# A change to a kernel

A Trainium2 kernel in raw Bass. Each change is traced through the code before it is run; then its result is given, and at the end why.

## The inputs

From the reference program:

~~~python
D_MODEL = 1024
BATCH = 1
SEQ = 256
DEPTH = 1
MIX_WIDTH = D_MODEL
ATT_HEADS = 8
ATT_HEAD_DIM = 64
ATT_W = ATT_HEADS * ATT_HEAD_DIM
ROPE_DIM = ATT_HEAD_DIM // 4
ROPE_THETA = 500000.0
MOBA_BLOCK = 256
MOBA_TOPK = 3
Q_BLOCK = 64
MLSTM_HEADS = 4
MLSTM_QK_DIM = 64
MLSTM_V_DIM = 128
ML_QK_W = MLSTM_HEADS * MLSTM_QK_DIM
ML_V_W = MLSTM_HEADS * MLSTM_V_DIM
MLSTM_CHUNK = 64
D_FF = 4 * D_MODEL
EPS = 1e-6
IN_SPLITS = (ATT_W, ATT_W, ATT_W, ML_QK_W, ML_QK_W, ML_V_W, ML_V_W, MLSTM_HEADS, MLSTM_HEADS)
IN_WIDTH = 3 * ATT_W + 2 * ML_QK_W + 2 * ML_V_W + 2 * MLSTM_HEADS
DEPTH_2 = 2
ATTN_HEADS = 4
HEAD_DIM = 64
ATTN_W = ATTN_HEADS * 2 * HEAD_DIM
ROT_DIM = HEAD_DIM // 4
Q_BLOCK_2 = 128
CONV_W = 512
CONV_K = 31
D_FF_2 = ((int(math.ceil(8 * D_MODEL / 3)) + 255) // 256) * 256
N_BRANCH = 2
Q_OFF = 0
K_OFF = Q_OFF + ATTN_W
V_OFF = K_OFF + ATTN_W
C_OFF = V_OFF + ATTN_W
G_OFF = C_OFF + 2 * CONV_W
N_IN = G_OFF + N_BRANCH * D_MODEL
N_MOD = 6
def setup_inputs(seed=0):
    out = dict(first_inputs(seed))
    for name, value in second_inputs(seed + 1).items():
        if name != "x":
            out[name + "_2"] = value
    return out
def setup_inputs(seed=0):
    import zlib
    import numpy as np
    out = dict(_drawn_inputs(seed))
    spreads = {}
    factors = {'b_igate': 28.357,
     'g_mlstm_out': 3.505,
     'g_mix_post': 3.405,
     'g_mlp_pre': 4.018,
     'g_mlp_post': 4.231,
     'ada_b_2': 3.423,
     'norm1_g_2': 8.0,
     'lambda_q1_2': 6.925,
     'lambda_k1_2': 5.012,
     'subln_g_2': 38.71,
     'dw_conv_b_2': 25.402,
     'conv_ln_g_2': 45.947,
     'conv_ln_b_2': 43.769,
     'norm2_g_2': 8.0,
     'final_g_2': 32.152,
     'lambda_q2_2': 2.698}
    for name, (base, spread) in spreads.items():
        noise = np.random.default_rng([zlib.crc32(name.encode()), seed]).standard_normal(out[name].shape)
        drawn = base * np.exp(spread * noise) if base else spread * noise
        out[name] = __import__('jax').numpy.asarray(drawn.astype(out[name].dtype))
    for name, factor in factors.items():
        out[name] = (out[name] * factor).astype(out[name].dtype)
    return out
~~~

## The kernel

This version passes the check below. Parts that the changes do not touch are left out, as marked.

~~~python
from contextlib import ExitStack
import numpy as np
import concourse.bass as bass
from concourse import mybir
F32 = mybir.dt.float32
F32R = mybir.dt.float32r
I32 = mybir.dt.int32
ALU = mybir.AluOpType
ACT = mybir.ActivationFunctionType
AX = mybir.AxisListType
P = 128
S = 256
TT = S // P
D = 1024
KD = D // P
GF = 512
GT = GF // P
CK = 4
RING = 3
LEAD = 2
EPS = 1e-6
EPS_SUB = 1e-5
QK = 64
# ... lines 24 to 28 left out
UNITS = 8
TAPS = 31
MH = 4
LAYERS = 2
MODS = 48
ADA_GROUPS = MODS // GT
ADA_K = 2
# ... lines 36 to 41 left out
C_ID, C_ROT, C_ONE = 0, P, 2 * P
C_ADD, C_MUL, C_FREQ = 3 * P, 6 * P, 9 * P
C_ALL = 9 * P + 1
def constants():
# ... lines 46 to 48 left out
    half = QK // 8
# ... lines 50 to 70 left out
    def __call__(self, name, by=1):
# ... lines 72 to 75 left out
class Own:
    def __init__(self, eng, sem, steps):
        self.eng, self.sem, self.steps, self.n, self.last = eng, sem, steps, Tally(), None
# ... lines 79 to 85 left out
def plan(t):
    chunks, groups = [], {}
    def group(name, w, cols, tiles, start=0):
        _, ids = groups.setdefault(name, (len(groups), []))
        for k in range(start, tiles, CK):
            nk = min(CK, tiles - k)
            rows = w[k * P:(k + nk) * P, :]
# ... lines 93 to 122 left out
    return chunks, groups
def two_blocks(nc, t, consts, out):
    chunks, groups = plan(t)
    NCH = len(chunks)
    first = {name: ids[0] for name, (_, ids) in groups.items()}
    at0 = [first[("in", 2)] + 1, groups[("out", 0)][1][1], groups[("out", 1)][1][1]] + [first[("up", 1)] + 1 + 3 * i for i in range(5)]
    at0 += [first[("down", 0)] + i for i in (2, 5, 9, 13)]
    b = first[(0, "conv", 0)]
    at1 = [b + i for i in (3, 6, 9, 12, 16, 19, 22, 26, 29, 33, 36, 39)]
    ada_at = {c: (l, q) for l, at in enumerate((at0, at1)) for q, c in enumerate(at)}
    ada_work = {}
    for c, (l, q) in ada_at.items():
        for k in range(KD):
# ... lines 136 to 142 stand in the diff
        name = "lo_done_p" if c in by_pool else "lo_done_v"
        made[name] += 1
        low_done.append((name, made[name]))
    pack, srcs = {}, [
        ("g_mix_pre", t["g_mix_pre"][0], KD), ("g_mlstm", t["g_mlstm_out"][0], MH), ("g_mix_post", t["g_mix_post"][0], KD),
        ("g_mlp_pre", t["g_mlp_pre"][0], KD), ("g_mlp_post", t["g_mlp_post"][0], KD), ("c", t["c_2"][0], KD),
        ("final", t["final_g_2"], KD)]
    for l in range(LAYERS):
        srcs += [(("norm1", l), t["norm1_g_2"][l], KD), (("norm2", l), t["norm2_g_2"][l], KD), (("subln", l), t["subln_g_2"][l], 1),
                 (("convb", l), t["dw_conv_b_2"][l], GT), (("lng", l), t["conv_ln_g_2"][l], GT), (("lnb", l), t["conv_ln_b_2"][l], GT)]
    NROW = 0
# ... lines 154 to 160 stand in the diff
        count[c % RING] += 16 * len(parts)
        landed.append(count[c % RING])
    with ExitStack() as ctx:
        def sb(name, shape, dt=F32, on=ctx):
            return on.enter_context(nc.sbuf_tensor(name, shape, dt))
# ... lines 166 to 168 left out
        def sem(name):
            if name not in sems:
                sems[name] = nc.alloc_semaphore(name)
            return sems[name]
# ... lines 173 to 180 left out
        cst = sb("cst", [P, C_ALL])
        x = sb("x", [P, KD, S])
        act_hi = sb("act_hi", [P, KD, S], F32R)
        act_lo = sb("act_lo", [P, KD, S], F32R)
# ... lines 185 to 195 left out
        nlam = sb("nlam", [P, LAYERS])
        mixA = ExitStack()
        qk1 = sb("qk1", [P, KD, S], on=mixA)
        v1 = sb("v1", [P, TT, GF], on=mixA)
        early = ExitStack()
        xin = sb("xin", [P, TT, D], on=early)
# ... lines 202 to 207 left out
        att_hi = sb("att_hi", [P, 4, S], F32R, on=att)
        att_lo = sb("att_lo", [P, 4, S], F32R, on=att)
# ... lines 210 to 215 left out
        pA = sb("pA", [P, 2, 3 * P], on=mixA)
# ... lines 217 to 220 left out
        rows = sb("rows", [P, P], on=mixA)
# ... lines 222 to 225 left out
        lams = sb("lams", [1, 16], on=mixA)
# ... lines 227 to 233 left out
        cu = sb("cu", [P, GT, S + TAPS - 1], on=mixB)
        cacc = sb("cacc", [P, GT, S], on=mixB)
        csq = sb("csq", [P, GT, S], on=mixB)
# ... lines 237 to 251 left out
        ident = cst[:, C_ID:C_ID + P]
        rot = cst[:, C_ROT:C_ROT + P]
        ones = cst[:, C_ONE:C_ONE + P]
        def pcols(name):
            at, _, tiles = pack[name]
            return parT[:, at:at + tiles]
        def banks(name):
            g = groups[name][0]
            return mm[:, 2 * (g % 2):2 * (g % 2) + 2, :]
        def tile_of(src, f):
            return src[:, f // 2, (f % 2) * S:(f % 2) * S + S]
        def freed(name):
            g = groups[name][0]
# ... lines 265 to 271 stand in the diff
            return sorted(groups[(l, "out", 0)][1] + groups[(l, "out", 1)][1])
# ... lines 273 to 281 stand in the diff
                if c >= RING:
                    name, value = low_done[c - RING]
                    sp.wait_ge(sem(name), value)
                for at, w, src in parts:
                    sp.dma_start(raw[:, c % RING, 0:nk, at:at + w], src).then_inc(sem(f"raw_loaded{c % RING}"), 16)
            for i in range(4):
                sp.wait_ge(sem("out_ready"), i + 1)
                kh, tt = i // TT, i % TT
                f = slice(kh * GF, kh * GF + GF)
                sp.dma_start(out[0, tt * P:tt * P + P, f], outt[:, tt, f]).then_inc(sem("stored"), 16)
            sp.wait_ge(sem("stored"), 64)
        @block.tensor
        def _(pe):
            n = Tally()
            def bank(i):
                used = n.seen(f"bank{i}")
                n(f"bank{i}")
                if used:
                    pe.wait_ge(sem(f"bank{i}_free"), used)
                return pa if i == "a" else pv[i]
            def full(ins, i):
                ins.then_inc(sem(f"bank{i}_full"), 1)
            def wait(name, by=1):
                pe.wait_ge(sem(name), n(name, by))
# ... lines 306 to 314 left out
            def chunk(name, j, a_hi, a_lo, token_major=False, ready=None, per=1):
                g, ids = groups[name]
                c = ids[j]
                nk = chunks[c][0]
                if j == 0 and g >= 2:
                    pe.wait_ge(sem(f"group_free{g % 2}"), g // 2)
                pe.wait_ge(sem(low_done[c][0]), low_done[c][1])
                w_hi, w_lo = hi[:, c % RING], lo[:, c % RING]
                b0 = 2 * (g % 2)
                for kk in range(nk):
                    k = CK * j + kk
                    if ready and k % per == 0:
                        wait(ready)
                    ends = j == len(ids) - 1 and kk == nk - 1
                    if token_major:
                        for tt in range(TT):
                            tok = slice(tt * P, tt * P + P)
                            for i, (a, w) in enumerate(((a_hi, w_hi), (a_lo, w_hi), (a_hi, w_lo))):
                                ins = pe.matmul(mm[:, b0 + tt, :], a[:, k, tok], w[:, kk, :], start=(k == 0 and i == 0),
                                                stop=(ends and i == 2), skip_group_check=True)
                    elif not (name in ahead_of_norm and j == len(ids) - 1):
                        ins = tile_products(b0, c % RING, kk, k, range(GT), a_hi, a_lo, ends)
                if name in ahead_of_norm and j == len(ids) - 1:
                    for pair in range(2):
                        for kk in range(nk):
                            ins = tile_products(b0, c % RING, kk, CK * j + kk, (2 * pair, 2 * pair + 1), a_hi, a_lo, kk == nk - 1)
                        if pair == 0:
                            ins.then_inc(sem("half_done"), 1)
                ins.then_inc(sem("mm_done"), 1)
                if c in ada_at:
                    wait("ada_ready")
                    i = n.seen("ada_ready") - 1
                    full(pe.matmul(bank(2)[:], ones, ada_acc[:, i % 2, :], start=True, stop=True), 2)
            def product(name, a_hi, a_lo, **kw):
                for j in range(len(groups[name][1])):
                    chunk(name, j, a_hi, a_lo, **kw)
            def sum_squares():
                bank("a")
                for pair in range(KD // 2):
                    wait("sq_ready")
# ... lines 355 to 362 stand in the diff
                        full(pe.matmul(bank(i)[:], rot, qk[:, k:k + 2, :], start=True, stop=True), i)
            def scores(qk, u):
                b = bank(0)
                r = slice(QK * (u % 2), QK * (u % 2) + QK)
                q, k = qk[r, u // 2, :], qk[r, 4 + u // 2, :]
# ... lines 368 to 370 left out
            def turn(p):
                wait("probs_ready")
                b = bank(1)
# ... lines 374 to 377 left out
            def apply_v(pt, v, f0, width, r0, last):
                pe.wait_ge(sem("bank1_free"), turned.pop(0))
                b = bank(2) if r0 == 0 else pv[2]
                o = b[r0:r0 + width, :]
                pe.matmul(o[:, 0:S], v[:, 0, f0:f0 + width], pt[:, 0:S], start=True, stop=False, skip_group_check=True)
                ins = pe.matmul(o[:, P:S], v[:, 1, f0:f0 + width], pt[:, S:3 * P], start=False, stop=True, skip_group_check=True)
                if last:
                    full(ins, 2)
            def head_squares():
# ... lines 387 to 401 stand in the diff
            b = bank(2)
# ... lines 403 to 420 stand in the diff
                for k in range(KD):
# ... lines 422 to 439 stand in the diff
            b = bank(0)
            for tt in range(TT):
                ins = pe.transpose(b[:, 4 * tt:4 * tt + 4], gate[:, 5, tt * P:tt * P + P], ident[0:4, 0:4])
            full(ins, 0)
            for g in (3, 4, 5):
                pe.wait_ge(sem(freed(("in", g))[0]), freed(("in", g))[1])
            def m_scores(h):
                full(pe.matmul(bank(1)[:], ident[0:4, h:h + 1].to_broadcast([4, P]), gate[:, 2:4, :], start=True, stop=True), 1)
                b = bank(0)
                r = slice(QK * (h % 2), QK * (h % 2) + QK)
# ... lines 450 to 452 left out
            def m_sums(h):
                wait("mweights_ready")
                b = bank(2)
                w = pA[:, h % 2, :]
                f = slice(h * P, (h + 1) * P)
                pe.matmul(b[:, 0:S], mv[:, 0, f], w[:, 0:S], start=True, stop=False, skip_group_check=True)
                pe.matmul(b[:, P:S], mv[:, 1, f], w[:, S:3 * P], start=False, stop=True, skip_group_check=True)
                pe.matmul(b[:, S:2 * S], ones, w[:, 0:S], start=False, stop=False, skip_group_check=True)
# ... lines 461 to 472 stand in the diff
                chunk(("out", half), 1, act_hi, act_lo, ready=None if half else "act_ready")
            for _ in range(2):
                sum_squares()
            for g in range(8):
                product(("up", g), act_hi, act_lo, ready="act_ready" if g == 0 else None)
            product(("down", 0), u_hi, u_lo, ready="u_ready", per=4)
            product(("down", 1), u_hi, u_lo)
            for _ in range(2):
                sum_squares()
            for l in range(LAYERS):
                product((l, "in", 3), act_hi, act_lo, ready="act_ready")
                for g in (4, 0, 1):
                    product((l, "in", g), act_hi, act_lo)
                chunk((l, "in", 2), 0, act_hi, act_lo, token_major=True)
                for g in (0, 1):
                    pe.wait_ge(sem(freed((l, "in", g))[0]), freed((l, "in", g))[1])
# ... lines 489 to 492 left out
                for i in range(UNITS + 2):
# ... lines 494 to 511 left out
                    if i % 2 == 0 and i >= 2:
                        if i == 2:
                            pe.wait_ge(sem(freed((l, "in", 2))[0]), freed((l, "in", 2))[1])
# ... lines 515 to 539 left out
        def _(act):
            a = Own(act, sem, "act_step")
            n = Tally()
            def wait(name, by=1):
                act.wait_ge(sem(name), n(name, by))
            def full(i):
                wait(f"bank{i}_full")
                return pa if i == "a" else pv[i]
            def split(c):
                if c >= NCH:
                    return
                act.wait_ge(sem(f"raw_loaded{c % RING}"), landed[c])
                if c >= RING:
                    act.wait_ge(sem("mm_done"), c - RING + 1)
                nk = chunks[c][0]
                a(act.activation(hi[:, c % RING, 0:nk, :], raw[:, c % RING, 0:nk, :], ACT.Copy), "hi_done")
            def steps(name):
                for c in groups[name][1]:
                    split(c + LEAD)
            def complete(name):
                act.wait_ge(sem("mm_done"), groups[name][1][-1] + 1)
                return banks(name)
            def evacuate(name, dst, func=ACT.Copy, scale=1.0):
                a(act.activation(dst, complete(name), func, scale=scale), *freed(name))
# ... lines 564 to 577 left out
            def squares_of_x(ready="x_ready"):
                log_tables()
                for pair in range(KD // 2):
                    wait(ready)
                    k = slice(2 * pair, 2 * pair + 2)
                    a(act.activation(sq[:, k, :], x[:, k, :], ACT.Square), "sq_ready")
            def high_of_norm(src, shift=None):
                for k in range(KD):
                    wait("hf_ready")
                    bias = shift[:, k:k + 1] if shift is not None else 0.0
                    a(act.activation(act_hi[:, k, :], src(k), ACT.Identity, bias=bias), "act_hi_ready")
            def high(src, dst, ready, done, scale=1.0):
                wait(ready)
                a(act.activation(dst, src, ACT.Copy, scale=scale), done)
            def exps(u, s, p):
                wait("max_ready")
                i = u % 2
                for q, (lo_, hi_) in enumerate(((0, P), (P, 3 * P))):
                    a(act.activation(p[:, i, lo_:hi_], s[:, i, lo_:hi_], ACT.Exp, scale=-1.0, bias=small[:, 2 + 2 * i + q:3 + 2 * i + q],
# ... lines 597 to 603 stand in the diff
            squares_of_x("x_tiles_ready")
            split(0)
            wait("eps_ready")
            rstd_from(D, 0, 0)
            high_of_norm(lambda k: hng[:, k, :])
            split(1)
            wait("c_loaded")
            a(act.activation(ca[:, 0, :], pcols("c"), ACT.Exp, scale=-1.0), "c_exp_ready")
            wait("lam_dots_ready")
# ... lines 613 to 624 stand in the diff
            a.settle()
# ... lines 626 to 631 stand in the diff
                    name, j = todoA[i]
                    split(groups[name][1][j] + LEAD)
                if i + 1 < UNITS:
                    exps(i + 1, sA, pA)
# ... lines 636 to 642 stand in the diff
                    else:
                        evacuate(name, mo[:, :, :], other(ACT.Tanh), 0.5)
                if i >= 2 and i % 2 == 0:
                    h = i // 2 - 1
                    high(hf[:, h % 2, :], att_hi[:, h, :], "of_ready", "act_hi_ready")
# ... lines 648 to 667 left out
            def post_norm(stage):
                log_tables()
                src = complete((stage, 0))
# ... lines 671 to 673 left out
                src = banks((stage, 1))
# ... lines 675 to 679 left out
            for c in groups[("out", 0)][1][1:] + groups[("out", 1)][1][1:]:
                split(c + LEAD)
            post_norm("out")
            squares_of_x()
            rstd_from(D, 0, 1)
            high_of_norm(lambda k: hf[:, k % 4, :])
            for g in range(8):
                steps(("up", g))
                if g:
                    act.wait_ge(sem("u_hi_ready"), g)
                a(act.activation(sq[:, 0:4, :], complete(("up", g)), ACT.Relu), *freed(("up", g)))
                high(sq[:, 4:8, :], u_hi[:, 4 * g:4 * g + 4, :], "u_f32_ready", "u_hi_ready")
            steps(("down", 0))
            steps(("down", 1))
            post_norm("down")
            for l in range(LAYERS):
                squares_of_x()
                rstd_from(D, 0, 1)
                high_of_norm(lambda k: hf[:, k % 4, :], shift=modT[:, l * MODS:l * MODS + KD])
                steps((l, "in", 3))
                steps((l, "in", 4))
                evacuate((l, "in", 4), csq[:, :, :], other(ACT.Tanh), 0.5)
                for g in (0, 1):
                    steps((l, "in", g))
                    evacuate((l, "in", g), qk2[:, 4 * g:4 * g + 4, :])
                steps((l, "in", 2))
                evacuate((l, "in", 2), v2[:, :, :])
                exps(0, sB, pB)
                for i in range(UNITS + 2):
                    if i < UNITS:
                        name, j = todoB(l)[i]
                        split(groups[name][1][j] + LEAD)
                    else:
                        split(groups[(l, "conv", i - UNITS)][1][0] + LEAD)
                    if i + 1 < UNITS:
# ... lines 715 to 757 left out
        def _(pool):
            p = Own(pool, sem, "pool_step")
            loads = LAYERS * ADA_GROUPS * KD // ADA_K
            def load(j):
# ... lines 762 to 764 left out
                src = t["ada_w_2"][i // ADA_GROUPS, k * P:(k + ADA_K) * P, i % ADA_GROUPS * GF:(i % ADA_GROUPS + 1) * GF]
                pool.dma_start(ada_raw[:, j % ADA_RING], src.rearrange("(k p) f -> p k f", p=P)).then_inc(sem(f"ada_loaded{j % ADA_RING}"), 16)
            def ada(i, k):
# ... lines 768 to 774 left out
                p(pool.tensor_scalar(w if k else acc, w, ca[:, 1, k:k + 1], 0.0, ALU.mult, ALU.add))
                if k:
                    p.settle()
                    p(pool.tensor_tensor(acc, acc, w, ALU.add), "ada_ready" if k == KD - 1 else None)
# ... lines 779 to 781 left out
            def split(c):
                if c not in by_pool:
                    return
                pool.wait_ge(sem("hi_done"), c + 1)
# ... lines 786 to 791 stand in the diff
            for i, name in enumerate(("lambda_q1_2", "lambda_k1_2", "lambda_q2_2", "lambda_k2_2")):
                for l in range(LAYERS):
                    pool.dma_start(pairs[0:1, l, i // 2, i % 2, :], t[name][l:l + 1, :]).then_inc(sem("lam_loaded"), 16)
# ... lines 795 to 798 left out
            for c in range(NCH):
                split(c + LEAD)
# ... lines 801 to 803 left out
        def _(dve):
            v = Own(dve, sem, "dve_step")
            n = Tally()
            def wait(name, by=1):
                dve.wait_ge(sem(name), n(name, by))
            def full(i):
                wait(f"bank{i}_full")
                return pv[i]
            def link(ins, name=None, value=None):
                v(ins, name, value)
                v.settle()
            def split(c):
                if c >= NCH or c in by_pool:
                    return
                dve.wait_ge(sem("hi_done"), c + 1)
                nk = chunks[c][0]
                v(dve.tensor_tensor(lo[:, c % RING, 0:nk, :], raw[:, c % RING, 0:nk, :], hi[:, c % RING, 0:nk, :].bitcast(F32),
                                    ALU.subtract), "lo_done_v")
            def ada_columns(c):
                if c not in ada_at:
                    return
                l, q = ada_at[c]
                b = full(2)
                m = hf[:, 0:2, :].rearrange("p a (b c) -> p (a b) c", b=2)
                link(dve.tensor_tensor(m, b[:].rearrange("p (f j) -> p f j", f=GT), ident.unsqueeze(1).to_broadcast([P, GT, P]), ALU.mult), "bank2_free")
                dve.sem_inc(sem("ada_reduced"), 1)
                link(dve.tensor_reduce(small[:, 10:14], m, AX.X, ALU.add))
                mc = slice(l * MODS + q * GT, l * MODS + q * GT + GT)
                link(dve.tensor_tensor(modT[:, mc], small[:, 10:14], adabT[:, mc], ALU.add))
            def steps(name):
                for c in groups[name][1]:
                    split(c + LEAD)
                    ada_columns(c)
            def complete(name):
                dve.wait_ge(sem("mm_done"), groups[name][1][-1] + 1)
                return banks(name)
# ... lines 840 to 864 left out
            def conv_work(l):
                for j in range(TAPS):
                    for k in range(GT):
                        w = convw[:, GT * l + k, j:j + 1]
                        src = cu[:, k, j:j + S]
                        name = "conv_done" if j == TAPS - 1 else f"conv_step{k}"
                        if j == 0:
                            v(dve.tensor_scalar(cacc[:, k, :], src, w, pcols(("convb", l))[:, k:k + 1], ALU.mult, ALU.add), name)
                        else:
                            dve.wait_ge(sem(f"conv_step{k}"), v.n.seen(f"conv_step{k}"))
                            v(dve.scalar_tensor_tensor(out=cacc[:, k, :], in0=src, scalar=w, in1=cacc[:, k, :], op0=ALU.mult, op1=ALU.add), name)
                        yield
            def softmax_max(u, s):
                b = full(0)
                i = u % 2
                for q, (lo_, hi_) in enumerate(((0, P), (P, 3 * P))):
                    v(dve.tensor_tensor_reduce(out=s[:, i, lo_:hi_], in0=b[:, lo_:hi_], in1=cst[:, C_ADD + lo_:C_ADD + hi_], scale=-SCALE,
                                               scalar=FAR, op0=ALU.add, op1=ALU.min, accum_out=small[:, 2 + 2 * i + q:3 + 2 * i + q]),
# ... lines 883 to 890 stand in the diff
                    k = slice(2 * j, 2 * j + 2)
                    sn = tabs[:, blk, 0:S].unsqueeze(1).to_broadcast([P, 2, S])
                    cs = tabs[:, blk, S:2 * S].unsqueeze(1).to_broadcast([P, 2, S])
                    v(dve.tensor_tensor(z, b[:].rearrange("p (a s) -> p a s", a=2), sn, ALU.mult), f"bank{i}_free")
                    link(dve.tensor_tensor(qk[:, k, :], qk[:, k, :], cs, ALU.mult))
                    link(dve.tensor_tensor(qk[:, k, :], qk[:, k, :], z, ALU.add), "rope_done")
            def reduce_angles(i, ang):
                tmp, r = hf[:, 0, :], hf[:, 1, :]
                link(dve.tensor_scalar(tmp, ang, 1.0 / (2.0 * np.pi), MAGIC, ALU.mult, ALU.add))
                link(dve.tensor_scalar(tmp, tmp, MAGIC, None, ALU.subtract))
                link(dve.scalar_tensor_tensor(out=r, in0=tmp, scalar=-TWO_PI[0], in1=ang, op0=ALU.mult, op1=ALU.add))
                link(dve.scalar_tensor_tensor(out=r, in0=tmp, scalar=-TWO_PI[1], in1=r, op0=ALU.mult, op1=ALU.add))
                link(dve.scalar_tensor_tensor(out=r, in0=tmp, scalar=-TWO_PI[2], in1=r, op0=ALU.mult, op1=ALU.add))
# ... lines 904 to 920 left out
            v(dve.tensor_scalar(convw[:], full(2)[:, 0:32 * LAYERS * GT].rearrange("p (i j) -> p i j", j=32)[:, :, 0:TAPS], 0.5, None, ALU.mult), "bank2_free")
            split(0)
            normalise(pcols("g_mix_pre"), 0, lambda k: hng[:, k, :])
            split(1)
            wait("c_exp_ready")
            link(dve.tensor_scalar(ca[:, 0, :], ca[:, 0, :], 1.0, None, ALU.add))
            link(dve.reciprocal(ca[:, 0, :], ca[:, 0, :]))
            link(dve.tensor_tensor(ca[:, 1, :], ca[:, 0, :], pcols("c"), ALU.mult), "c_ready")
            wait("lam_loaded", 16 * 4 * LAYERS)
            link(dve.tensor_tensor(lamp[0:1, :, :], lamr[0:1, :, 0, :], lamr[0:1, :, 1, :], ALU.mult))
            v(dve.tensor_reduce(lams[0:1, 0:4], lamp[0:1, :, :], AX.X, ALU.add), "lam_dots_ready")
            v(dve.tensor_scalar(cols[:, 32:36], pcols("g_mlstm"), 0.5, None, ALU.mult))
            for l in range(LAYERS):
                v(dve.tensor_scalar(cols[:, 36 + l:37 + l], pcols(("subln", l)), 1.0 - LAMBDA_INIT[l], None, ALU.mult))
            steps(("in", 0))
            wait("lam_exps_ready")
            e = lams[0:1, 4:8].rearrange("o (l c) -> o l c", c=2)
            link(dve.tensor_tensor(lams[0:1, 8:10], e[:, :, 1], e[:, :, 0], ALU.subtract))
# ... lines 939 to 956 stand in the diff
            v(dve.tensor_scalar(gate[:, 1, :], b[0:4, S:2 * S], gbias[:, 1:2], None, ALU.add), "bank2_free")
# ... lines 958 to 963 stand in the diff
                link(dve.tensor_tensor_scan(gate[:, 4, :], gate[:, 3, :], gate[:, 7, :], 0.0, ALU.add, ALU.add))
                link(dve.tensor_tensor(gate[:, 5, :], gate[:, 0, :], gate[:, 4, :], ALU.subtract))
                link(dve.tensor_tensor_scan(gate[:, 6, :], gate[:, 5, :], gate[:, 5, :], 0.0, ALU.max, ALU.max))
                link(dve.tensor_scalar(gate[:, 2, :], gate[:, 6, :], -1.0, None, ALU.mult))
                link(dve.tensor_tensor(gate[:, 3, :], gate[:, 2, :], gate[:, 4, :], ALU.subtract), "gate_rows_ready")
            def probs(u, p):
                i = u % 2
                wait("exp_done", 2)
                r = small[:, 14 + 2 * i:16 + 2 * i]
                link(dve.reciprocal(r, small[:, 6 + 2 * i:8 + 2 * i]))
                v(dve.tensor_scalar(p[:, i, 0:P], p[:, i, 0:P], r[:, 0:1], None, ALU.mult))
                v(dve.tensor_scalar(p[:, i, P:3 * P], p[:, i, P:3 * P], r[:, 1:2], None, ALU.mult), "probs_ready")
            softmax_max(0, sA)
            gate_rows()
            for i in range(UNITS + 1):
# ... lines 979 to 984 stand in the diff
                    softmax_max(i + 1, sA)
                if i >= 2 and i % 2 == 0:
                    h = i // 2 - 1
                    v(dve.tensor_copy(hf[:, h % 2, :], full(2)[:, 0:S]), "bank2_free")
                    v.settle()
                    dve.sem_inc(sem("of_ready"), 1)
                    low(hf[:, h % 2, :], att_hi[:, h, :], att_lo[:, h, :], "act_hi_ready", "act_ready")
            link(dve.tensor_copy(acol[:].rearrange("p t h -> p (t h)"), full(0)[:, 0:8]), "bank0_free")
            def m_args(h):
                dve.wait_ge(sem("bank1_free"), UNITS + h + 1)
                i = h % 2
                v(dve.tensor_scalar(sA[:, i, 0:S], bcA[:, i, 0:S], acol[:, 0, h:h + 1], 0.0, ALU.add, ALU.min))
                v(dve.tensor_scalar(sA[:, i, S:3 * P], bcA[:, i, P:S], acol[:, 1, h:h + 1], 0.0, ALU.add, ALU.min), "mexp_arg_ready")
            def m_weights(h):
                i = h % 2
                wait("mexp_done", 2)
                link(dve.tensor_tensor(sA[:, i, :], sA[:, i, :], cst[:, C_MUL:C_MUL + 3 * P], ALU.mult))
                link(dve.scalar_tensor_tensor(out=pA[:, i, :], in0=full(0)[:, 0:3 * P], scalar=SCALE, in1=sA[:, i, :],
                                              op0=ALU.mult, op1=ALU.mult), "bank0_free")
                dve.sem_inc(sem("mweights_ready"), 1)
            def m_out(h):
# ... lines 1006 to 1011 left out
                link(dve.tensor_tensor(hmA[:, i, :], b[:, 0:S], d, ALU.mult), "bank2_free")
                dve.sem_inc(sem("hm_ready"), 1)
            def m_final(h):
# ... lines 1015 to 1018 left out
                v(dve.scalar_tensor_tensor(out=hf[:, i, :], in0=mo[:, h, :], scalar=1.0, in1=hf[:, 2 + i, :], op0=ALU.add, op1=ALU.mult), "of_ready", MH + h + 1)
                low(hf[:, i, :], act_hi[:, 4 + h, :], act_lo[:, 4 + h, :], "act_hi_ready", "act_ready")
                v.settle()
            m_args(0)
            m_weights(0)
            for h in range(MH + 1):
                if h in fill_at:
# ... lines 1026 to 1035 stand in the diff
                wait("rstd_ready")
                n("half_done")
                for pair in range(KD // 2):
                    name = (stage, pair // 2)
                    src = complete(name)
                    for a in range(2):
                        k = 2 * pair + a
                        f = k % GT
                        ins = dve.scalar_tensor_tensor(out=hf[:, f, :], in0=tile_of(src, f), scalar=gain[:, k:k + 1], in1=rstd[:, 0, :],
                                                       op0=ALU.mult, op1=ALU.mult)
                        v(ins, *(freed(name) if f == GT - 1 else ()))
                    v.settle()
                    k, f = slice(2 * pair, 2 * pair + 2), slice(2 * (pair % 2), 2 * (pair % 2) + 2)
                    link(dve.tensor_tensor(x[:, k, :], x[:, k, :], hf[:, f, :], ALU.add), "x_ready")
            for c in groups[("out", 0)][1][1:] + groups[("out", 1)][1][1:]:
# ... lines 1051 to 1065 left out
            def update(name, half, gain):
                src = banks(name)
                for f in range(GT):
# ... lines 1069 to 1075 left out
                    v(ins, *(freed(name) if f == GT - 1 else ()))
# ... lines 1077 to 1079 left out
            for l in range(LAYERS):
                mod = [modT[:, l * MODS + i * KD:l * MODS + (i + 1) * KD] for i in range(6)]
                gain1, gate1, gain2, gate2 = (cols[:, 8 * i:8 * i + 8] for i in range(4))
                v(dve.scalar_tensor_tensor(out=gain1, in0=mod[1], scalar=1.0, in1=pcols(("norm1", l)), op0=ALU.add, op1=ALU.mult))
                v(dve.tensor_scalar(gate1, mod[2], 1.0, None, ALU.add))
                v(dve.scalar_tensor_tensor(out=gain2, in0=mod[4], scalar=1.0, in1=pcols(("norm2", l)), op0=ALU.add, op1=ALU.mult))
                link(dve.tensor_scalar(gate2, mod[5], 1.0, None, ALU.add))
                link(dve.tensor_scalar(cols[:, 40:44], pcols(("lnb", l)), 0.5, None, ALU.mult))
                normalise(gain1, 1, lambda k: hf[:, k % 4, :], shift=mod[0])
                steps((l, "in", 3))
                steps((l, "in", 4))
                link(dve.memset(cu[:, :, 0:TAPS - 1], 0.0))
                name, value = freed((l, "in", 4))
                dve.wait_ge(sem(name), value)
                src = complete((l, "in", 3)).rearrange("p b (a s) -> p (b a) s", a=2)
                link(dve.scalar_tensor_tensor(out=cu[:, :, TAPS - 1:], in0=csq[:], scalar=1.0, in1=src, op0=ALU.add, op1=ALU.mult), *freed((l, "in", 3)))
                conv = conv_work(l)
                def taps(count):
                    for _ in range(count):
                        next(conv, None)
                for c in groups[(l, "in", 0)][1] + groups[(l, "in", 1)][1]:
                    split(c + LEAD)
                    taps(13)
                first_v, second_v = groups[(l, "in", 2)][1]
                split(first_v + LEAD)
                taps(6)
                rope(qk2, 1)
                split(second_v + LEAD)
# ... lines 1108 to 1112 left out
                def gate_branch(branch, half):
                    at = (8 if branch == "conv" else 0) + 4 * half
                    g = gates[:, at:at + 4, :]
                    link(dve.scalar_tensor_tensor(out=g, in0=g, scalar=1.0, in1=complete((l, branch, half)).rearrange("p b (a s) -> p (b a) s", a=2),
                                                  op0=ALU.add, op1=ALU.mult), *freed((l, branch, half)))
                for i in range(UNITS + 2):
                    if i < UNITS:
                        name, j = todoB(l)[i]
                        split(groups[name][1][j] + LEAD)
                        c = i % 2
                        wait("exp_done", 2)
                        r = small[:, 14 + 2 * c:16 + 2 * c]
                        link(dve.reciprocal(r, small[:, 6 + 2 * c:8 + 2 * c]))
                        if c:
                            link(dve.tensor_scalar(r, r, nlam[:, l:l + 1], None, ALU.mult))
                        for q, (lo_, hi_) in enumerate(((0, P), (P, 3 * P))):
                            pc = pB[:, c, lo_:hi_]
                            if c == 0:
                                v(dve.tensor_scalar(pc, pc, r[:, q:q + 1], None, ALU.mult))
                            else:
                                v(dve.scalar_tensor_tensor(out=pc, in0=pc, scalar=r[:, q:q + 1], in1=pB[:, 0, lo_:hi_], op0=ALU.mult, op1=ALU.add),
                                  "probs_ready" if q else None)
                        v.settle()
                    else:
                        c = groups[(l, "conv", i - UNITS)][1][0]
                        split(c + LEAD)
                        ada_columns(c)
                    if i + 1 < UNITS:
                        softmax_max(i + 1, sB)
                    if i == CONV_END + 1:
                        link(dve.tensor_scalar(hf[:, 2, :], full(2)[:, 0:S], 1.0 / GF, None, ALU.mult), "bank2_free")
                        link(dve.tensor_tensor(cacc[:], cacc[:], hf[:, 2:3, :].to_broadcast([P, GT, S]), ALU.subtract), "centred")
                    if i % 2 == 0 and i >= 2:
                        if i >= 4:
                            low_of_head(i // 2 - 2)
                        link(dve.tensor_copy(oB[:], full(2)[:, 0:S]), "bank2_free")
# ... lines 1149 to 1187 left out
                for g in range(11):
                    steps((l, "ffn", g))
                    src = complete((l, "ffn", g))
# ... lines 1191 to 1216 left out
def kernel(**inputs):
# ... lines 1218 to 1229 left out
    consts = nc.dram_tensor("constants_dram", c.shape, _mybir.dt.float32, kind="ExternalInput").ap()
# ... lines 1231 to 1234 left out
~~~

## The check

Each version is built for the chip and then run in the instruction-level simulator with its race detector on. The run must end, and the outputs must be finite and agree with the reference within bounds. A version can fail by a data race, a semaphore race, a deadlock, NaN or inf, wrong values, a read of memory that it has not written, or a refusal by the build. The simulator fills memory that was never written with NaN and refuses most reads of bytes that still belong to an earlier tile.

## Change 1, to the kernel above

~~~diff
--- before.py
+++ after.py
@@ -136,7 +136,7 @@
             ada_work.setdefault(c - 3 + 3 * k // KD, []).append((l * ADA_GROUPS + q, k))
     by_pool = set()
     for l in range(LAYERS):
-        by_pool |= set(range(first[(l, "in", 0)], first[(l, "conv", 0)]))
+        by_pool |= set(range(first[(l, "in", 1)], first[(l, "conv", 0)]))
     by_pool |= set(range(first[(1, "ffn", 0)], NCH, 2))
     low_done, made = [], {"lo_done_v": 0, "lo_done_p": 0}
     for c in range(NCH):
@@ -154,7 +154,6 @@
     for name, ap, tiles in srcs:
         pack[name] = (NROW, ap, tiles)
         NROW += tiles
-    PARAM_DMAS = len(srcs) + 2
     NMOD = LAYERS * MODS
     landed, count = [], [0] * RING
     for c, (nk, parts) in enumerate(chunks):
@@ -265,7 +264,7 @@
             return f"group_free{g % 2}", g // 2 + 1
         fill_at = {0: 0, 2: 1}
         ahead_of_norm = [("out", 1), ("down", 1)] + [(l, stage, 1) for l in range(LAYERS) for stage in ("out", "down")]
-        todoA = [(("in", g), j) for g in (3, 4, 5) for j in range(2)]
+        todoA = [(("in", 2), 1)] + [(("in", g), j) for g in (3, 4, 5) for j in range(2)]
         def todoB(l):
             return [((l, "in", g), j) for g in (5, 6, 7, 8) for j in range(2)]
         def out_chunks(l):
@@ -273,9 +272,11 @@
         block = ctx.enter_context(nc.Block())
         @block.sync
         def _(sp):
-            for tt in range(TT):
-                sp.dma_start(xin[:, tt, :], t["x"][0, tt * P:tt * P + P, :]).then_inc(sem("x_loaded"), 16)
-            sp.dma_start(cst[:], consts).then_inc(sem("const_loaded"), 16)
+            sp.dma_start(cst[:, C_ID:C_ID + P], consts[:, C_ID:C_ID + P]).then_inc(sem("const_loaded"), 16)
+            for f in (slice(0, D // 2), slice(D // 2, D)):
+                for tt in range(TT):
+                    sp.dma_start(xin[:, tt, f], t["x"][0, tt * P:tt * P + P, f]).then_inc(sem("x_loaded"), 16)
+            sp.dma_start(cst[:, P:], consts[:, P:]).then_inc(sem("const_loaded"), 16)
             sp.dma_start(posi[0:1, 0:S], t["positions"]).then_inc(sem("pos_loaded"), 16)
             sp.dma_start(posi[0:1, S:2 * S], t["positions_2"]).then_inc(sem("pos_loaded"), 16)
             for c, (nk, parts) in enumerate(chunks):
@@ -355,8 +356,8 @@
                     for k in (2 * pair, 2 * pair + 1):
                         ins = pe.matmul(pa[:, 0:S], ones, sq[:, k, :], start=(k == 0), stop=(k == KD - 1))
                 full(ins, "a")
-            def rope(qk):
-                for name in ("q", "k"):
+            def rope(qk, names="qk"):
+                for name in names:
                     for j in range(2):
                         i = 2 * j
                         k = (0 if name == "q" else 4) + 2 * j
@@ -387,15 +388,19 @@
                 wait("hsq_ready")
                 full(pe.matmul(bank("a")[:, 0:S], ones, sq[:, 0, :], start=True, stop=True), "a")
             pe.wait_ge(sem("const_loaded"), 16)
-            pe.wait_ge(sem("x_loaded"), 16 * TT)
             for j in range(4):
+                if j % 2 == 0:
+                    pe.wait_ge(sem("x_loaded"), 16 * TT * (j // 2 + 1))
                 i = 2 * (j % 2)
                 b = bank(i)
                 for a, k in enumerate((2 * j, 2 * j + 1)):
                     for tt in range(TT):
                         ins = pe.transpose(b[:, a * S + tt * P:a * S + tt * P + P], xin[:, tt, k * P:(k + 1) * P], ident)
                 full(ins, i)
-            pe.wait_ge(sem("params_loaded"), 16 * PARAM_DMAS)
+            pe.wait_ge(sem("const_loaded"), 32)
+            sum_squares()
+            pe.wait_ge(sem("params_loaded"), 16 * (2 + len(srcs[::2])))
+            pe.wait_ge(sem("more_params_loaded"), 16 * len(srcs[1::2]))
             b = bank(0)
             pe.transpose(b[:, 0:NROW], rows[0:NROW, :], ident[0:NROW, 0:NROW])
             full(pe.transpose(b[:, P:P + NMOD], adab[0:NMOD, :], ident[0:NMOD, 0:NMOD]), 0)
@@ -403,18 +408,13 @@
             for i in range(LAYERS * GT):
                 ins = pe.transpose(b[:, 32 * i:32 * i + TAPS], cwr[0:TAPS, i // GT, (i % GT) * P:(i % GT + 1) * P], ident[0:TAPS, 0:TAPS])
             full(ins, 2)
-            sum_squares()
             wait("positions_ready")
             full(pe.matmul(bank(0)[:], ones[0:1, :], posf[0:1, :], start=True, stop=True), 0)
             product(("in", 0), act_hi, act_lo, ready="act_ready")
-            wait("lam_ready")
-            full(pe.matmul(bank(2)[:, 0:LAYERS], ones[0:1, :], lams[0:1, 8:8 + LAYERS], start=True, stop=True), 2)
-            product(("in", 1), act_hi, act_lo)
-            chunk(("in", 2), 0, act_hi, act_lo, token_major=True)
+            chunk(("in", 1), 0, act_hi, act_lo)
             pe.wait_ge(sem(freed(("in", 0))[0]), freed(("in", 0))[1])
-            pe.wait_ge(sem(freed(("in", 1))[0]), freed(("in", 1))[1])
-            rope(qk1)
-            chunk(("in", 2), 1, act_hi, act_lo, token_major=True)
+            rope(qk1, "q")
+            chunk(("in", 1), 1, act_hi, act_lo)
             pe.wait_ge(sem("gate_weights_loaded"), 48)
             b = bank(2)
             for half in range(2):
@@ -422,18 +422,24 @@
                     ins = pe.matmul(b[0:4, half * S:half * S + S], wg[:, k, 4 * half:4 * half + 4], hng[:, k, :],
                                     start=(k == 0 and half == 0), stop=(k == KD - 1), skip_group_check=True)
             full(ins, 2)
+            pe.wait_ge(sem(freed(("in", 1))[0]), freed(("in", 1))[1])
+            rope(qk1, "k")
+            chunk(("in", 2), 0, act_hi, act_lo, token_major=True)
+            wait("lam_ready")
+            full(pe.matmul(bank(2)[:, 0:LAYERS], ones[0:1, :], lams[0:1, 8:8 + LAYERS], start=True, stop=True), 2)
             wait("rope_done", 4)
-            pe.wait_ge(sem(freed(("in", 2))[0]), freed(("in", 2))[1])
             scores(qk1, 0)
             for i in range(UNITS + 1):
                 if i < len(todoA):
                     name, j = todoA[i]
-                    chunk(name, j, act_hi, act_lo, token_major=(name == ("in", 4)))
+                    chunk(name, j, act_hi, act_lo, token_major=name in (("in", 2), ("in", 4)))
                 if i + 1 < UNITS:
                     scores(qk1, i + 1)
                 if i < UNITS:
                     turn(pA[:, i % 2, :])
                 u = i - 1
+                if u == 0:
+                    pe.wait_ge(sem(freed(("in", 2))[0]), freed(("in", 2))[1])
                 if u >= 0:
                     apply_v(ptA[:, u % 2, :], v1, u * QK, QK, QK * (u % 2), u % 2 == 1)
             wait("gate_rows_ready")
@@ -461,12 +467,12 @@
                 full(pe.matmul(b[:, S + P:2 * S], ones, w[:, S:3 * P], start=False, stop=True, skip_group_check=True), 2)
             m_scores(0)
             for h in range(MH + 1):
-                if h in fill_at:
-                    chunk(("out", fill_at[h]), 0, att_hi, att_lo, ready=None if h else "act_ready")
                 if h + 1 < MH:
                     m_scores(h + 1)
                 if h < MH:
                     m_sums(h)
+                if h in fill_at:
+                    chunk(("out", fill_at[h]), 0, att_hi, att_lo, ready=None if h else "act_ready")
                 if h:
                     head_squares()
             for half in range(2):
@@ -597,7 +603,7 @@
                                      accum_out=small[:, 6 + 2 * i + q:7 + 2 * i + q]), "exp_done")
             def take_turned(pt):
                 a(act.activation(pt, full(1)[:, 0:3 * P], ACT.Copy), "bank1_free")
-            for name, (r, ap, tiles) in pack.items():
+            for r, ap, tiles in list(pack.values())[::2]:
                 act.dma_start(rows[r:r + tiles, :], ap.rearrange("(r p) -> r p", p=P)).then_inc(sem("params_loaded"), 16)
             act.dma_start(adab[0:NMOD, :], t["ada_b_2"].rearrange("l (r p) -> (l r) p", p=P)).then_inc(sem("params_loaded"), 16)
             act.dma_start(cwr[0:TAPS, :, :], t["dw_conv_w_2"].rearrange("l j o c -> j (l o) c")).then_inc(sem("params_loaded"), 16)
@@ -613,12 +619,11 @@
             a(act.activation(lams[0:1, 4:8], lams[0:1, 0:4], ACT.Exp), "lam_exps_ready")
             steps(("in", 0))
             evacuate(("in", 0), qk1[:, 0:4, :])
-            steps(("in", 1))
+            split(groups[("in", 1)][1][0] + LEAD)
             wait("angles_ready")
             a(act.activation(tabs[:, :, :], tabs[:, :, :], other(ACT.Sin)), "tables_ready")
+            split(groups[("in", 1)][1][1] + LEAD)
             evacuate(("in", 1), qk1[:, 4:8, :])
-            steps(("in", 2))
-            evacuate(("in", 2), v1[:, :, :])
             log_tables()
             wait("gates_biased")
             a(act.activation(gate[:, 2, :], gate[:, 1, :], ACT.Abs))
@@ -626,6 +631,7 @@
             a(act.activation(gate[:, 2, :], gate[:, 2, :], ACT.Exp, scale=-1.0))
             a.settle()
             a(act.activation(gate[:, 2, :], gate[:, 2, :], ACT.Ln, bias=1.0), "softplus_ready")
+            split(groups[("in", 2)][1][0] + LEAD)
             exps(0, sA, pA)
             for i in range(UNITS + 1):
                 if i < len(todoA):
@@ -636,7 +642,9 @@
                 if i < UNITS:
                     take_turned(ptA[:, i % 2, :])
                 if i < len(todoA) and j == 1:
-                    if name[1] == 3:
+                    if name[1] == 2:
+                        evacuate(name, v1[:, :, :])
+                    elif name[1] == 3:
                         evacuate(name, mqk[:, :, :])
                     elif name[1] == 4:
                         evacuate(name, mv[:, :, :])
@@ -786,6 +794,9 @@
                 nk = chunks[c][0]
                 p(pool.tensor_tensor(lo[:, c % RING, 0:nk, :], raw[:, c % RING, 0:nk, :], hi[:, c % RING, 0:nk, :].bitcast(F32),
                                      ALU.subtract), "lo_done_p")
+            for r, ap, tiles in list(pack.values())[1::2]:
+                pool.dma_start(rows[r:r + tiles, :], ap.rearrange("(r p) -> r p", p=P)).then_inc(sem("more_params_loaded"), 16)
+            pool.wait_ge(sem("x_loaded"), 32 * TT)
             for j in range(ADA_RING):
                 load(j)
             pairs = lamr[:].rearrange("o (l c) i d -> o l c i d", c=2)
@@ -883,8 +894,8 @@
                       "bank0_free" if q else None)
                 v.settle()
                 dve.sem_inc(sem("max_ready"), 1)
-            def rope(qk, blk):
-                for j in range(4):
+            def rope(qk, blk, names="qk"):
+                for j in [j for j in range(4) if "qqkk"[j] in names]:
                     i = 2 * (j % 2)
                     b = full(i)
                     z = hf[:, 0:2, :]
@@ -939,18 +950,14 @@
             link(dve.tensor_scalar(lams[0:1, 8:9], lams[0:1, 8:9], -LAMBDA_INIT[0], None, ALU.add))
             v(dve.tensor_scalar(lams[0:1, 9:10], lams[0:1, 9:10], -LAMBDA_INIT[1], None, ALU.add), "lam_ready")
             b = full(0)
-            dve.wait_ge(sem("const_loaded"), 16)
+            dve.wait_ge(sem("const_loaded"), 32)
             link(dve.tensor_scalar(hf[:, 2:4, :], b[:].rearrange("p (a s) -> p a s", a=2), cst[:, C_FREQ:C_FREQ + 1], None, ALU.mult), "bank0_free")
             reduce_angles(0, hf[:, 2, :])
             reduce_angles(1, hf[:, 3, :])
-            steps(("in", 1))
-            link(dve.tensor_copy(nlam[:], full(2)[:, 0:LAYERS]), "bank2_free")
+            split(groups[("in", 1)][1][0] + LEAD)
             wait("tables_ready")
-            for c in groups[("in", 2)][1]:
-                split(c + LEAD)
-                if c == groups[("in", 2)][1][0]:
-                    rope(qk1, 0)
-                ada_columns(c)
+            rope(qk1, 0, "q")
+            split(groups[("in", 1)][1][1] + LEAD)
             b = full(2)
             wait("gate_weights_loaded", 48)
             v(dve.tensor_scalar(gate[:, 0, :], b[0:4, 0:S], gbias[:, 0:1], None, ALU.add))
@@ -958,6 +965,9 @@
             v.settle()
             dve.sem_inc(sem("gates_biased"), 1)
             link(dve.memset(gate[:, 7, :], 0.0))
+            rope(qk1, 0, "k")
+            split(groups[("in", 2)][1][0] + LEAD)
+            link(dve.tensor_copy(nlam[:], full(2)[:, 0:LAYERS]), "bank2_free")
             def gate_rows():
                 wait("softplus_ready")
                 link(dve.scalar_tensor_tensor(out=gate[:, 3, :], in0=gate[:, 1, :], scalar=0.0, in1=gate[:, 2, :], op0=ALU.min, op1=ALU.subtract))
@@ -979,6 +989,7 @@
                 if i < len(todoA):
                     name, j = todoA[i]
                     split(groups[name][1][j] + LEAD)
+                    ada_columns(groups[name][1][j])
                 if i < UNITS:
                     probs(i, pA)
                 if i + 1 < UNITS:
@@ -1026,10 +1037,9 @@
                     split(groups[("out", fill_at[h])][1][0] + LEAD)
                 if h + 1 < MH:
                     m_args(h + 1)
+                    m_weights(h + 1)
                 if h < MH:
                     m_out(h)
-                if h + 1 < MH:
-                    m_weights(h + 1)
                 if h:
                     m_final(h - 1)
             def post_norm(stage, gain):
~~~

### Trace

1. The hunks in order:
- `by_pool` starts at `(l,"in",1)`, so both layers' `("in",0)` chunks go to DVE.
- `PARAM_DMAS` is removed.
- `todoA` gains `(("in",2),1)` in front and now has 7 entries.
- SP splits `cst` into two DMAs on `const_loaded` and `xin` into four on `x_loaded`.
- PE `rope` takes `names`.
- PE start: new waits of 32 and 64, `sum_squares` moved before the parameter transposes, and separate parameter semaphores.
- PE projections are reordered: rope q, gates, rope k, lambda. `freed(("in",2))` moves to u == 0.
- PE mLSTM loop: `chunk(("out",..))` moves behind `m_sums`.
- ACT issues half of the `rows` DMAs, with splits and evacuations moved. `v1` is evacuated inside the loop.
- Pool issues the other `rows` DMAs and waits `x_loaded` 64.
- DVE: matching rope, gate and nlam order, `ada_columns` in the loop, and `m_weights(h+1)` before `m_out(h)`.

2. `by_pool`. DVE's `split(c)` returns only for c in `by_pool`; Pool's returns for all others. `low_done` is built from the same set. Layer code calls DVE `split(c + LEAD)` throughout, so a moved chunk is still split exactly once, under the name PE waits on.

3. SP start. The queue issues, with no wait between: ident columns (`const_loaded` +16), xin tt0 first half, xin tt1 first half, xin tt0 second half, xin tt1 second half (each `x_loaded` +16), then `cst[:, P:]` (`const_loaded` +16). Totals are 32 and 64.

4. PE start. `pe.wait_ge(sem("const_loaded"), 16)` runs before `ident` is used. Could 16 be reached without the ident DMA finished? Two DMAs on that semaphore may be in flight. The Trainium skill's DMA page says that each participating SDMA engine posts its own +1, that completion is not FIFO per issuing engine, and that two DMAs in flight sharing one semaphore can satisfy the lower count together. So 15 increments of the first and 1 of the second meet the wait with ident partitions missing. No wait on SP keeps the second DMA back.

5. Same question for x. At j = 0 PE waits `16 * TT * (0 // 2 + 1)` = 32; at j = 2 it waits 64. At j = 0 four DMAs may be outstanding. SDMA engine 0 can finish its shares of all four (4 increments) while another has finished none of its second; 32 is reached by different sets. PE then transposes `xin[:, tt, 0:P]` from columns whose DMA has not wholly landed. The wait of 64 is the full total and is sound. The replaced line waited 32 when 32 was the total, so the ambiguity is new.

6. Do other printed waits rely on partial counts? `raw_loaded{c % RING}` is per slot, and SP waits `low_done[c - RING]` before reusing it; `ada_loaded` is per slot as well. `lam_loaded` is awaited at 16 * 4 * LAYERS, the gate weights at 48, and `stored` at its total 64. These printed waits use a total or a per-slot semaphore; the two waits of steps 4 and 5 are the exception. The finding stands.

7. Parameters. ACT issues `list(pack.values())[::2]` plus adab and cwr; PE waits `16 * (2 + len(srcs[::2]))`. Pool issues `[1::2]`; PE waits that total. `pack` follows `srcs` order, so the counts and rows match, and every row is covered. DVE waits `const_loaded` 32 before `C_FREQ`; PE waits 32 before `ones`. Pool's 32 * TT = 64 is the total.

8. Moved `sum_squares`. It needs `sq_ready` from ACT, which needs `x_tiles_ready` from the x evacuation and not the parameter transposes. Bank "a" differs from banks 0 and 2. The DVE lines between are left out; no cycle shows.

9. Bank order. PE fills positions 0, rope q 0 and 2, gates 2, rope k 0 and 2, lambda 2, scores 0. DVE consumes positions, `rope(qk1, 0, "q")`, gates `full(2)`, `"k"`, nlam `full(2)`, `softmax_max(0)`. The sequences agree.

10. Chunk dependences with RING 3. `("in",1)` is chunks 2 and 3; `("in",2)` is 4 and 5. `steps(("in",0))` splits 2 and 3. ACT `split(4)` needs `mm_done` 2, `split(5)` needs 3, `split(6)` needs 4 and `split(7)`, at i = 0, needs 5. PE runs chunk 4 before `scores(qk1, 0)`, so each is met. DVE splits 4, 5 and 6 after ACT's copies. ACT's table step waits for angles, which DVE makes before split 4, so that closes.

11. Loop trips. At i = 0 PE runs chunk 5 and the ada matmul into bank 2; DVE's `ada_columns` reads it before `probs(0)`, which PE's `turn` awaits afterwards. ACT evacuates v1 at the end of i = 0; PE waits for it at u = 0, i = 1. At i = 3 `("in",4)` needs `group_free0` 2, given by v1's evacuation. At i = 6 the last todoA entry `(("in",5),1)` runs; i = 7 and 8 have none. `ada_columns` uses hf[:, 0:2], which head outputs first use at i = 2.

12. mLSTM loop. PE issues `m_scores(h+1)` before `m_sums(h)`, so DVE's earlier `m_weights(h+1)` finds bank 0 full. It writes pA slot (h+1)%2, whose reader `m_sums(h-1)` was closed by `m_out(h-1)` on bank 2. At h = 3 no next head exists. ACT's matching order is left out and carries no verdict.

13. Weighing: the dependency order elsewhere holds in the printed lines. The first fault met is at PE's first two waits, `const_loaded` at 16 of 32 and `x_loaded` at 32 of 64, where increments of several outstanding DMAs can meet the same threshold. The forecast is a semaphore race reported there; the consequent unordered reads of ident and xin are the second way to name it. The remaining doubt is whether the checker treats same-queue DMAs as ordered.

Verdict before the run: it fails with a semaphore race (chance of passing: 27 in 100).

### Result

The version failed with a semaphore race.

~~~text
SemaphoreRace: SP (I-57) increments semaphore 100:const_loaded from 16 to 32 and is not ordered after PE (I-449)'s wait for it >= 16, which can be met by SP (I-52) (incremented it to 16) and also by this update: on hardware the wait may pass after either.
~~~

## Trying a fix

Step 4 found it: SP I-52 is the `ident` DMA and I-57 the `cst[:, P:]` DMA, sharing `const_loaded` around PE I-449's wait for 16. Step 5's `x_loaded` wait for 32 is the same slip. Each of these partial totals gets its own semaphore, so early waits keep their purpose.

~~~diff
--- before.py
+++ after.py
@@ -273,8 +273,8 @@
         @block.sync
         def _(sp):
-            sp.dma_start(cst[:, C_ID:C_ID + P], consts[:, C_ID:C_ID + P]).then_inc(sem("const_loaded"), 16)
-            for f in (slice(0, D // 2), slice(D // 2, D)):
+            sp.dma_start(cst[:, C_ID:C_ID + P], consts[:, C_ID:C_ID + P]).then_inc(sem("ident_loaded"), 16)
+            for part, f in enumerate((slice(0, D // 2), slice(D // 2, D))):
                 for tt in range(TT):
-                    sp.dma_start(xin[:, tt, f], t["x"][0, tt * P:tt * P + P, f]).then_inc(sem("x_loaded"), 16)
+                    sp.dma_start(xin[:, tt, f], t["x"][0, tt * P:tt * P + P, f]).then_inc(sem(f"x_loaded{part}"), 16)
             sp.dma_start(cst[:, P:], consts[:, P:]).then_inc(sem("const_loaded"), 16)
             sp.dma_start(posi[0:1, 0:S], t["positions"]).then_inc(sem("pos_loaded"), 16)
@@ -388,8 +388,8 @@
                 wait("hsq_ready")
                 full(pe.matmul(bank("a")[:, 0:S], ones, sq[:, 0, :], start=True, stop=True), "a")
-            pe.wait_ge(sem("const_loaded"), 16)
+            pe.wait_ge(sem("ident_loaded"), 16)
             for j in range(4):
                 if j % 2 == 0:
-                    pe.wait_ge(sem("x_loaded"), 16 * TT * (j // 2 + 1))
+                    pe.wait_ge(sem(f"x_loaded{j // 2}"), 16 * TT)
                 i = 2 * (j % 2)
                 b = bank(i)
@@ -398,5 +398,5 @@
                         ins = pe.transpose(b[:, a * S + tt * P:a * S + tt * P + P], xin[:, tt, k * P:(k + 1) * P], ident)
                 full(ins, i)
-            pe.wait_ge(sem("const_loaded"), 32)
+            pe.wait_ge(sem("const_loaded"), 16)
             sum_squares()
             pe.wait_ge(sem("params_loaded"), 16 * (2 + len(srcs[::2])))
@@ -797,5 +797,6 @@
             for r, ap, tiles in list(pack.values())[1::2]:
                 pool.dma_start(rows[r:r + tiles, :], ap.rearrange("(r p) -> r p", p=P)).then_inc(sem("more_params_loaded"), 16)
-            pool.wait_ge(sem("x_loaded"), 32 * TT)
+            for part in range(2):
+                pool.wait_ge(sem(f"x_loaded{part}"), 16 * TT)
             for j in range(ADA_RING):
                 load(j)
@@ -951,5 +952,5 @@
             v(dve.tensor_scalar(lams[0:1, 9:10], lams[0:1, 9:10], -LAMBDA_INIT[1], None, ALU.add), "lam_ready")
             b = full(0)
-            dve.wait_ge(sem("const_loaded"), 32)
+            dve.wait_ge(sem("const_loaded"), 16)
             link(dve.tensor_scalar(hf[:, 2:4, :], b[:].rearrange("p (a s) -> p a s", a=2), cst[:, C_FREQ:C_FREQ + 1], None, ALU.mult), "bank0_free")
             reduce_angles(0, hf[:, 2, :])
~~~

Every start wait now asks for the full total of its semaphore: 16 for `ident_loaded`, 16 for `const_loaded`, and 32 for each half of x. Two more semaphores are allocated, and a left-out wait on an old name or total would deadlock or leave a read unordered. The reordered mLSTM loop and the moved bank users could still hide a fault, but their printed orders agree, so passing is the likelier outcome. Chance of passing: 76 in 100.

The patched version passed the check.

The run confirms that the patched version is free of the race and builds, ends and agrees with the reference; it was not run on a chip. The patch cures the fault: each of the changed waits now asks for the whole total of its semaphore. It keeps the early start on the identity and on the first half of x, and gives up nothing of the change. The `x_loaded` hunks were not tested alone.

## Why change 1 failed

The rule is that a wait for part of what several DMAs add to a semaphore holds only if the increments it does not count are ordered after the wait, or after the increments it counts. The Trainium skill's DMA page gives the chip's side: each participating engine posts its own +1, so two DMAs in flight can fill a partial count together. A chip is exposed too: PE could transpose with identity partitions missing (not run). Before the change both waits asked for totals.

The trace in hindsight. Step 4 decided it, with the right pair of DMAs and the right threshold; step 3 supplied the totals 32 and 64. One sentence is too strong: step 2 says that DVE's `split(c)` returns only for c in `by_pool`, but it also returns for `c >= NCH`, which changes nothing for the moved chunks. Step 5's second fault, waiting for 32 of 64 on `x_loaded`, is the same pattern; the message does not name it, and the patched version lacks it. Step 6 calls 48 a total though the gate-weight DMAs are left out, and the waits on `ada_loaded` that it counts among the printed ones are left out too; step 8's x evacuation and step 12's ACT order are left out as well. The result settles the doubt in step 13: issue on one queue does not order these increments against the wait.

To carry over. When one load is split into several DMAs on the same semaphore, compare every wait's threshold with the total that can be in flight. A wait for part of it needs a semaphore of its own, or the DMAs that it does not count must be ordered after the wait or after the increments that it counts.
